# A change to a kernel

A Trainium2 kernel in raw Bass. Each change is traced through the code before it is run; then its result is given, and at the end why.

## The inputs

From the reference program:

~~~python
D_MODEL = 1024
BATCH = 1
SEQ = 128
DEPTH = 2
DEC_BATCH = 1
DEC_SEQ = 256
PAST_LEN = 128
GRID_W = 64
N_MIXERS = 2
N_RWKV_LAYERS = (DEPTH + 1) // 2
N_NA_LAYERS = DEPTH // 2
HEAD_DIM = 64
N_HEADS = D_MODEL // HEAD_DIM
DECAY_LORA = 64
ICLR_LORA = 64
GATE_LORA = 128
WIN_ROWS = 8
WIN_COLS = 16
N_GROUPS = 4
EXPERTS_PER_GROUP = 4
N_EXPERTS = N_GROUPS * EXPERTS_PER_GROUP
TOP_K_IN_GROUP = 2
D_EXPERT = 256
N_MOD = 6
NORM_EPS = 1e-6
GN_EPS = 64e-5
ATTN_BLOCK = 128
kernel_name = 'bidir_rwkv7_natten_hmoe_step'
~~~

The reference program's inputs, by name, type and shape:

~~~text
x_prompt: float32 [1, 128, 1024]
x_sample: float32 [1, 256, 1024]
c: float32 [1, 1024]
state_rwkv: float32 [1, 1, 2, 16, 64, 64]
cache_na_k: float32 [1, 1, 128, 16, 64]
cache_na_v: float32 [1, 1, 128, 16, 64]
c_ctx: float32 [1024]
norm_mix: float32 [2, 1024]
norm_ffn: float32 [2, 1024]
ada_w: float32 [2, 1024, 6144]
ada_b: float32 [2, 6144]
rwkv_mu: float32 [1, 6, 1024]
rwkv_w_r: float32 [1, 1024, 1024]
rwkv_w_k: float32 [1, 1024, 1024]
rwkv_w_v: float32 [1, 1024, 1024]
rwkv_w_o: float32 [1, 1024, 1024]
rwkv_w0: float32 [1, 2, 1024]
rwkv_w1: float32 [1, 2, 1024, 64]
rwkv_w2: float32 [1, 2, 64, 1024]
rwkv_a0: float32 [1, 2, 1024]
rwkv_a1: float32 [1, 2, 1024, 64]
rwkv_a2: float32 [1, 2, 64, 1024]
rwkv_g1: float32 [1, 1024, 128]
rwkv_g2: float32 [1, 128, 1024]
rwkv_k_k: float32 [1, 1024]
rwkv_k_a: float32 [1, 1024]
rwkv_r_k: float32 [1, 16, 64]
rwkv_lnx_g: float32 [1, 1024]
rwkv_lnx_b: float32 [1, 1024]
na_w_qkv: float32 [1, 1024, 3072]
na_w_o: float32 [1, 1024, 1024]
na_rpb: float32 [1, 16, 15, 31]
moe_w_grp: float32 [2, 1024, 4]
moe_b_grp: float32 [2, 4]
moe_w_exp: float32 [2, 1024, 16]
moe_b_exp: float32 [2, 16]
moe_w1: float32 [2, 16, 1024, 256]
moe_w3: float32 [2, 16, 1024, 256]
moe_w2: float32 [2, 16, 256, 1024]
final_norm: float32 [1024]
~~~

## The kernel

This version passes the check below. Parts that the changes do not touch are left out, as marked.

~~~python
from contextlib import ExitStack
import numpy as np
import concourse.bass as bass
from concourse import mybir
F32 = mybir.dt.float32
BF16 = mybir.dt.bfloat16
I32 = mybir.dt.int32
ALU = mybir.AluOpType
ACT = mybir.ActivationFunctionType
AX = mybir.AxisListType
P = 128
D = 1024
DC = D // P
# ... lines 14 to 16 left out
H, HD = 16, 64
NS = 6
PIECE = 2048
NE, DE = 16, 256
# ... lines 21 to 33 left out
GRID, ROWS = 64, LAT // 64
WIN_C = 16
BIG = 1e30
V_NMIX, V_NFFN, V_FIN, V_C, V_CCTX, V_MU, V_KK, V_KA, V_RK = 0, 16, 32, 40, 48, 56, 104, 112, 120
# ... lines 38 to 40 left out
S_Y, S_PF, S_PB, S_AF, S_AB, S_R, S_K, S_V, S_NKK = range(9)
NSLAB = 9
def constants():
    s = np.arange(P)
    same = (s[:, None] // HD) == (s[None, :] // HD)
    out = {
        "c_ident": np.eye(P),
        "c_block": same * 1.0,
# ... lines 49 to 57 left out
    reset = np.ones((P, NT, P + 1))
# ... lines 59 to 74 left out
    out["c_lower"] = np.tile(np.tril(np.ones((16, 16)), -1).reshape(1, 256), (P, 1))
# ... lines 76 to 88 left out
    out["c_count"] = np.concatenate([np.tile(s, (P, 1)), s[:, None] + P * np.arange(2 * NT) + 1,
                                     np.tile(BT * np.arange(1.0, THRESHOLDS + 1), (P, 1)),
                                     np.tile([float(b) for pair in PAIR for b in pair] + [-1.0], (P, 1))], 1)
    return {k: np.ascontiguousarray(v, dtype=np.float32) for k, v in out.items()}
class Kernel:
    def __init__(self, nc, a, ctx):
# ... lines 95 to 102 left out
        self.ws = sb("ws", [P, 2 * 4864])
        self.ident = sb("ident", [P, P])
        self.mean = sb("mean", [P, 1])
        self.vec = sb("vec", [P, NV])
# ... lines 107 to 128 left out
        self.side = [self.slab[:, i, D:D + PIECE] for i in (S_PB, S_AF, S_K, S_V, S_NKK, S_PF)]
# ... lines 130 to 137 left out
    def sem(self, name):
        self.phase_sems.append(self.nc.alloc_semaphore(name=name))
        return self.phase_sems[-1]
# ... lines 141 to 148 left out
    def act3(self, s):
        return self.slab[:, s, 0:DC * T].rearrange("p (c t) -> p c t", c=DC)
# ... lines 151 to 156 left out
def add_pieces(k):
# ... lines 158 to 182 left out
    def experts(layer):
        return [block_piece(n, layer, b) for s, pair in enumerate(PAIR) if s != SIDE
                for n in ("moe_w1", "moe_w3", "moe_w2") for b in pair if b < NE]
# ... lines 186 to 196 left out
    slot, before = n % NS, n - NS
# ... lines 198 to 200 left out
        sem, value = k.used[before]
# ... lines 202 to 219 left out
def phase_inputs(k):
    nc, a = k.nc, k.a
    consts_in, vec_in, x_in = k.sem("consts_in"), k.sem("vec_in"), k.sem("x_in")
# ... lines 223 to 226 left out
    x3 = k.act3(S_Y)
# ... lines 228 to 232 left out
    def _(block):
# ... lines 234 to 243 left out
        def _(act):
            load_tokens(k, act, xt, x_in)
# ... lines 246 to 251 left out
            c2 = k.vec[:, V_C:V_C + 16].rearrange("p (s c) -> p c s", s=2)
# ... lines 253 to 263 left out
        def _(pe):
# ... lines 265 to 272 left out
            pe.wait_ge(x_in, 32)
# ... lines 274 to 280 left out
        def _(dve):
            dve.wait_ge(vec_t, 1)
            nc.vector.tensor_copy(k.vec[:], vp).then_inc(vec_ok, 1)
            dve.wait_ge(vec_ok, 1)
            nc.vector.tensor_scalar(k.omka[:], k.vec[:, V_KA:V_KA + 8], -1.0, 1.0, ALU.mult, ALU.add).then_inc(x_half, 1)
            mu = k.vec[:, V_MU:V_MU + 6 * DC]
# ... lines 287 to 297 left out
class Norm:
    ACT_PART, POOL_PART, DVE_PART = (0, 2, 4, 6), (1, 3, 5), (7,)
    SQ = 5000
    def __init__(self, k, name, x_slab, h_slab, tmp_slab, v_gain, mod_at, banks):
# ... lines 302 to 305 left out
        self.x, self.h, self.tmp = k.act3(x_slab), k.act3(h_slab), k.act3(tmp_slab)
        self.gain = k.vec[:, v_gain:v_gain + DC]
# ... lines 308 to 337 left out
    def take_root(self, act, sums):
        act.wait_ge(self.summed, sums)
        self.k.nc.scalar.activation(self.root, self.ms, ACT.Sqrt, bias=self.k.eps[:]).then_inc(self.rooted, 1)
# ... lines 341 to 349 left out
    def scale(self, dve):
# ... lines 351 to 357 left out
    def shift_act(self, act, part):
        act.wait_ge(self.gained, 1)
        for c in part:
            act.wait_ge(self.scaled, c + 1)
            for s, (t0, t1) in enumerate(((0, CTX), (CTX, T))):
                self.k.nc.scalar.activation(self.h[:, c, t0:t1], self.tmp[:, c, t0:t1], ACT.Identity,
                                            bias=self.k.mod[:, self.mod_at + c, s:s + 1], scale=self.gs[:, c, s:s + 1]).then_inc(self.moved, 1)
    def shift_on(self, eng, ops, part):
        eng.wait_ge(self.gained, 1)
        for c in part:
# ... lines 368 to 376 left out
def phase_ada(k):
# ... lines 378 to 384 left out
    squares = k.act3(S_AF)
    @k.block()
    def _(block):
# ... lines 388 to 425 left out
        def _(dve):
# ... lines 427 to 432 left out
            norm.scale(dve)
            dve.wait_ge(turned, 1)
            bias = k.vec[:, V_ADAB:V_ADAB + 16].rearrange("p (g t) -> p g t", g=4)
            nc.vector.tensor_tensor(k.mod[:, 0:16, :].rearrange("p (g t) s -> p g t s", g=4), acc,
                                    bias.unsqueeze(3).to_broadcast([P, 4, 4, 2]), ALU.add).then_inc(added, 1)
# ... lines 438 to 440 left out
def phase_rwkv_project(k):
# ... lines 442 to 447 left out
    h, both = k.act3(S_PF), k.act3(S_PB)
    MU = [0, 1, 4, 5, 2, 3]
    mix = [k.act3(i) for i in (S_AF, S_AB, S_Y, S_AF, S_AB, S_AF)]
    FREE = [0, 0, 0, 8, 9, 11]
    r3, k3, v3 = k.act3(S_R), k.act3(S_K), k.tok3(S_V)
# ... lines 453 to 464 left out
    def _(block):
        @block.vector
        def _(dve):
            add_sides(0, 4)
            dve.wait_ge(step, 6)
            for i, mu in enumerate(MU):
                for c in range(DC):
# ... lines 472 to 475 left out
                    nc.vector.scalar_tensor_tensor(mix[i][:, c, :], both[:, c, :], k.vec[:, V_MU + 8 * mu + c:V_MU + 8 * mu + c + 1],
# ... lines 477 to 578 left out
            nc.scalar.activation(k.sgate[:], bank(DC + 2)[:, 0:T], ACT.Sigmoid).then_inc(read_out, 1)
            prepare(5)
            o = DC + 3
            for c in range(DC):
                act.wait_ge(proj, o + 1)
                nc.scalar.copy(k3[:, c, :], bank(o)[:, 0:T]).then_inc(read_out, 1)
                o += 1
            for j in range(4):
                for n in range(NT):
                    act.wait_ge(proj, o + 1)
                    nc.scalar.copy(v3[:, n, 256 * j:256 * j + 256], bank(o)[:, 0:256]).then_inc(read_out, 1)
                    o += 1
            act.wait_ge(zero_out, 80)
            act.wait_ge(tables_in, 80)
RATES_T, RESET, NORMS, MIDS = 1024, 5888, 6280, 6432
STATE = (2048, 6912)
ADA = [(0, j) for j in range(4, 12)] + [(1, j) for j in range(12)]
ADA_SLOTS = (5, 0, 1, 2)
def load_ada(k, eng, i):
    n, half = divmod(i, 2)
    layer, j = ADA[n]
    src = k.a["ada_w"][layer].rearrange("(c p) n -> p c n", p=P)[:, 4 * half:4 * half + 4, 512 * j:512 * j + 512]
    eng.dma_start(k.ring[:, ADA_SLOTS[i % 4], :].rearrange("p (c n) -> p c n", c=4), src).then_inc(k.ada_in[i % 4], 16)
def phase_scan(k):
    nc = k.nc
    WORDS = 4864
    k.taken += 1 + NS
    def pair(name):
        return [k.sem(f"scan_{name}{d}") for d in range(2)]
    exp_ar, exp_kb, exp_rest, staged, rate_ok, first_ok, tmp_ok, rest_ok = (pair(n) for n in ("exp_ar", "exp_kb", "exp_rest", "staged", "rate_ok", "first_ok", "tmp_ok", "rest_ok"))
    a_done, a_ok, t_done, t_ok, x_done, x_ok, xt_done, xt_ok = (
        pair(n) for n in ("a_done", "a_ok", "t_done", "t_ok", "x_done", "x_ok", "xt_done", "xt_ok"))
    r_done, r_ok, u_done, u_ok, y_done, y_ok = (pair(n) for n in ("r_done", "r_ok", "u_done", "u_ok", "y_done", "y_ok"))
    half_done, half_ok, late_done, u_all = (pair(n) for n in ("half_done", "half_ok", "late_done", "u_all"))
    khat_ok, kt_done, kt_ok, s_done, s_copied, s_out, s_step, s_ok = (
        pair(n) for n in ("khat_ok", "kt_done", "kt_ok", "s_done", "s_copied", "s_out", "s_step", "s_ok"))
    band_ok, band_out, x_in = (pair(n) for n in ("band_ok", "band_out", "x_in"))
    small_in, solved, z_ok, z_out = (k.sem("scan_" + n) for n in ("small_in", "solved", "z_ok", "z_out"))
    LV = len(LEVELS)
    TILE = [(0, 0), (1, 2), (2, 1)]
    SPREAD = [(c, e) for c in range(2) for e in range(2)]
    def at(step, q, per, local):
        return q * per + (4 * per * step + local)
    ROUNDS = [(step, q) for step in range(3) for q in range(4)]
    LAST = ROUNDS[-1]
    def place(r, d):
        return ROUNDS[r][1], TILE[ROUNDS[r][0]][d], r % 2
    ada_mul, ada_ok, sel_done, sel_ok, mod_ok = (k.sem("scan_" + n) for n in ("ada_mul", "ada_ok", "sel_done", "sel_ok", "mod_ok"))
    MOD_PAIRS = len(ADA) // 2
    z_done, z_read, scanned, mid_ok, centred = (pair(n) for n in ("z_done", "z_read", "scanned", "mid_ok", "centred"))
    kk_scaled, kk_ready, kk_squared, kk_summed, kk_floored, kk_rooted, kk_inverse, cast_done, nkk_ok, state_turned, state_ok, edges_ok, edge_zero = (
# ... lines 630 to 636 stand in the diff
    rate_in = [k.ws[:, RATES_T + T * i:RATES_T + T * i + T] for i in range(2)]
    lora = k.slab[:, S_Y, 0:2 * D]
    reset = k.ws[:, RESET:RESET + NT * (P + 1)]
    norm2, norm, inverse = (k.ws[:, NORMS + 48 * i:NORMS + 48 * i + 48] for i in range(3))
    mid = [k.ws[:, MIDS + 24 * d:MIDS + 24 * d + 24] for d in range(2)]
    state = [k.ws[0:HD, at:at + D] for at in STATE]
    k3, kk, sq = k.act3(S_K), k.act3(S_NKK), k.act3(S_AF)
    sums = k.psum[:, 1, T:T + 48]
    def z_bank(d, i):
        return k.psum[:, 4 * d + 3 * (i % 2), 0:T]
    def norms_of(v, b):
        return v[:, 6 * BATCH[b][0]:6 * BATCH[b][1]]
    class Dir:
        def __init__(self, d):
            w = k.ws[:, WORDS * d:WORDS * (d + 1)]
            lent = k.ring[:, 3 + d, :]
            self.ars, self.kbs = [], []
            for x in (w, lent):
                self.ars.append(x[:, 0:512].rearrange("p (c g t) -> p c g t", c=2, g=2))
                self.kbs.append(x[:, 512:1024].rearrange("p (g c t) -> p g c t", g=2, c=2))
            self.tmp = lent[:, 1024:1280].rearrange("p (c t) -> p c t", c=2)
            self.rate = lent[:, 1280:1536].rearrange("p (c t) -> p c t", c=2)
            self.s = self.s_ctx = lent[:, 1536:1664].rearrange("p (c n) -> p c n", c=2)
            self.s0 = lent[:, 1664:1792].rearrange("p (c n) -> p c n", c=2)
            self.square = lent[0:64, 1792:2048].rearrange("p (i j) -> p i j", i=16)
            self.ak = w[:, 1024:2048].rearrange("p (e c g t) -> p e c g t", e=2, c=2, g=2)
            self.ab = w[:, 2048:3072].rearrange("p (e c g t) -> p e c g t", e=2, c=2, g=2)
            self.x = w[:, 3072:3584].rearrange("p (u t) -> p u t", u=4)
            self.kt = w[:, 3072:3584].rearrange("p (g c f) -> p g c f", g=2, c=2)
            self.xt = w[:, 3584:4096].rearrange("p (u t) -> p u t", u=4)
            self.t1 = w[:, 4096:4352].rearrange("p (u n) -> p u n", u=4)
            self.r = self.t1
            self.u = w[:, 4352:4608].rearrange("p (u n) -> p u n", u=4)
            self.band = lent[:, 1280:1536].rearrange("p (u n) -> p u n", u=4)
            self.v = w[:, 4608:4864].rearrange("p (c e n) -> p c e n", c=2, e=2)
            self.rows = w[:, 4096:4608]
            self.p = k.p4((S_PF, S_PB)[d])
            self.a = k.act3((S_AF, S_AB)[d])
            self.bank = 4 * d
            self.w_end = (k.epe, k.ep0)[d][:, d]
            self.w_mid = (k.ep0, k.epe)[d][:, d]
            self.late = slice(64, 128) if d == 0 else slice(0, 64)
            self.early = slice(0, 64) if d == 0 else slice(64, 128)
            spots = k.a["bands"][d].rearrange("(u n) -> u n", u=4)
            self.band_rows = [spots[:, 4160 * h:4160 * h + 4096].rearrange("u (s n) -> s u n", n=64) for h in range(2)]
            inverses = [k.a["inverses"][(i + d) % 2, d] for i in range(2)]
            self.z_rows = [z.rearrange("(u n) -> u n", u=4)[:, 0:P * P].rearrange("u (s t) -> s u t", t=P) for z in inverses]
        def halves(self, x, level):
            return x.rearrange("p u (b h m) -> p u b h m", h=2, m=1 << level)
    D2 = [Dir(0), Dir(1)]
    small, solution, solution_t = D2[0].square, D2[1].square, k.solution_t[:].rearrange("p (i j) -> p i j", i=16)
# ... lines 688 to 693 left out
    def _(block):
        @block.tensor
        def _(pe):
# ... lines 697 to 704 left out
            def pairs(b, odd, g, done):
                for c in range(2):
                    for e in range(2):
                        rows = slice(64 * e, 64 * e + 64)
# ... lines 709 to 712 left out
            def bands(r, part):
                odd = r % 2
                if part:
                    pe.wait_ge(band_half, r + 1)
                for d, b in enumerate(D2):
                    if part == 0:
                        pe.wait_ge(first_ok[d], 2 * r + 2)
                    for c in range(2):
                        for e in range(2):
                            h = (e + part) % 2
                            rows, toks = slice(64 * e, 64 * e + 64), slice(64 * h, 64 * h + 64)
# ... lines 724 to 726 left out
                last.then_inc((band_half, band_done)[part], 1)
            def modulate(m):
                for n in (2 * m, 2 * m + 1):
                    to_rows = slice(2, 34) if n % 2 == 0 else slice(0, 32)
# ... lines 731 to 744 left out
            def rates_in(lo, hi):
                for i in range(lo, hi):
# ... lines 747 to 750 left out
                    for d in range(2):
                        rows = slice(HD * d, HD * d + HD)
# ... lines 753 to 778 left out
            for part in range(2):
                bands(0, part)
# ... lines 781 to 798 left out
            for step, q in ROUNDS:
# ... lines 800 to 809 left out
                if r == 0:
                    for d in range(2):
                        pe.wait_ge(band_ok[d], 1)
                    for part in range(2):
                        bands(1, part)
                for d, b in enumerate(D2):
# ... lines 816 to 819 left out
                    if d == 1:
                        for n in range(2):
                            pe.wait_ge(band_ok[n], min(r + 2, len(ROUNDS)))
                    pairs(b, odd, 0, a_done[d])
                for i, l in enumerate(LEVELS):
                    for d, b in enumerate(D2):
                        if i == 0:
                            pe.wait_ge(x_in[d], 32 * r + 32)
# ... lines 828 to 830 left out
                        for u in range(4):
                            last = nc.tensor.matmul(k.psum[:, b.bank, 64 * u:64 * u + 64], b.ab[:, u // 2, u % 2, 0, :],
# ... lines 833 to 854 left out
                if step:
                    for d, b in enumerate(D2):
                        for c, e in SPREAD:
                            rows = slice(64 * e, 64 * e + 64)
# ... lines 859 to 871 left out
                def y_values(d):
# ... lines 873 to 875 left out
                    for c, e in SPREAD:
                        rows = slice(64 * e, 64 * e + 64)
                        nc.tensor.matmul(k.psum[rows, b.bank + 3 * e, P * c:P * c + P], b.v[:, c, e, :], b.ak[:, e, c, 1, :],
                                         start=c == 0, stop=False)
                def y_state(d):
                    b = D2[d]
                    for c, e in SPREAD:
                        rows = slice(64 * e, 64 * e + 64)
# ... lines 884 to 888 left out
                for u in range(4):
                    for d, b in enumerate(D2):
                        last = nc.tensor.matmul(k.psum[b.late, b.bank + 1, 64 * u:64 * u + 64], b.ab[b.early, u // 2, u % 2, 0, b.late],
# ... lines 892 to 918 left out
                if r + 2 < len(ROUNDS):
                    bands(r + 2, 0)
                for d, b in enumerate(D2):
                    for c, e in SPREAD:
                        rows = slice(64 * e, 64 * e + 64)
                        out = k.psum[rows, b.bank + 3 * e, P * c:P * c + P]
                        last = nc.tensor.matmul(out, b.u[:, 2 * e + c, :], b.ab[:, e, c, 1, :], start=False, stop=c == 1)
                    last.then_inc(y_done[d], 1)
                if r + 2 < len(ROUNDS):
# ... lines 928 to 931 left out
        def _(act):
            def exps(d, q, n, odd, which):
# ... lines 934 to 937 left out
                for i in which:
                    dst, sign = ((ar[:, :, 0, :], -1), (ar[:, :, 1, :], -1), (kb[:, 0, :, :], 1))[i]
                    nc.scalar.activation(dst, ins[i], ACT.Exp, scale=DECAY * (sign if d == 0 else -sign)).then_inc((exp_ar, exp_rest, exp_kb)[i][d], 1)
# ... lines 941 to 952 left out
            def sigmoids(lo, hi):
                for i in range(lo, hi):
                    kind, c = Z[i]
                    for d, b in enumerate(D2):
                        act.wait_ge(z_done[d], i + 1)
                        if kind == 0:
                            nc.scalar.activation(b.p[:, c, :, 1:P + 1], z_bank(d, i).rearrange("p (n t) -> p n t", n=NT), ACT.Sigmoid,
                                                 bias=k.vec[:, V_W0 + 8 * d + c:V_W0 + 8 * d + c + 1]).then_inc(z_read[d], 1)
                        else:
                            nc.scalar.activation(b.a[:, c, :], z_bank(d, i), ACT.Sigmoid,
                                                 bias=k.vec[:, V_A0 + 8 * d + c:V_A0 + 8 * d + c + 1]).then_inc(z_read[d], 1)
# ... lines 964 to 978 left out
            for d, b in enumerate(D2):
                act.wait_ge(centred[d], 3)
                nc.scalar.activation(k.ep0[:, d, :, :], b.p[:, :, :, 0], ACT.Exp, scale=DECAY).then_inc(edges_ok, 1)
                nc.scalar.activation(k.epe[:, d, :, :], b.p[:, :, :, P], ACT.Exp, scale=-DECAY).then_inc(edges_ok, 1)
# ... lines 983 to 987 left out
            for step, q in ROUNDS:
                odd = q % 2
                r = 4 * step + q
                if (step, q) != LAST:
                    for d in range(2):
                        if r:
                            act.wait_ge(y_done[d], r)
# ... lines 995 to 1008 left out
                for d, b in enumerate(D2):
                    act.wait_ge(r_done[d], r + 1)
                    nc.scalar.copy(b.r.rearrange("p (e c) n -> p e (c n)", e=2), k.psum[:, b.bank:b.bank + 2, 0:P]).then_inc(r_ok[d], 1)
                    if r + 2 < len(ROUNDS):
                        exps(d, *place(r + 2, d), (0,))
                for d, b in enumerate(D2):
                    act.wait_ge(u_done[d], r + 1)
                    nc.scalar.copy(b.u.rearrange("p u n -> p (u n)"), k.psum[:, b.bank + 2, 0:256]).then_inc(u_ok[d], 1)
                    if r + 2 < len(ROUNDS):
# ... lines 1018 to 1024 left out
                if r + 2 < len(ROUNDS):
                    band_copy(r + 2)
        @block.vector
        def _(dve):
            def scaled_ar(d, r):
                q, n, odd = place(r, d)
                ar = D2[d].ars[odd]
                nkk = k.act3(S_NKK)[:, bass.ds(2 * q, 2), bass.ds(P * n, P)]
                dve.wait_ge(exp_ar[d], r + 1)
                nc.vector.tensor_tensor(ar[:, :, 0, :], ar[:, :, 0, :], nkk, ALU.mult).then_inc(first_ok[d], 1)
            def scaled_kb(d, r):
# ... lines 1036 to 1038 left out
                if r == 1:
                    dve.wait_ge(rate_late[d], 1)
# ... lines 1041 to 1043 left out
            def scaled_rest(d, q, n, odd, r):
# ... lines 1045 to 1047 left out
                res, key = (k.act3(i)[:, bass.ds(2 * q, 2), toks] for i in (S_R, S_K))
                dve.wait_ge(exp_rest[d], r + 1)
                nc.vector.tensor_tensor(ar[:, :, 1, :], ar[:, :, 1, :], res, ALU.mult).then_inc(rest_ok[d], 1)
                for c in range(2):
                    nc.vector.tensor_scalar(b.tmp[:, c, :], b.a[:, bass.ds(2 * q + c, 1), toks].squeeze(1),
                                            k.vec[:, bass.ds(2 * q + (V_KA + c), 1)], k.omka[:, bass.ds(2 * q + c, 1)],
# ... lines 1054 to 1059 left out
            def masked(r, d, i):
# ... lines 1061 to 1063 left out
                dst = (b.ab, b.ak)[i].rearrange("p e c g t -> p (e c) g t")
                for part, cols in ((slice(0, P), b.late), (b.early, b.early)):
                    mask = k.causal[part, d, :, cols].unsqueeze(1).to_broadcast([part.stop - part.start, 4, 2, 64])
                    nc.vector.tensor_tensor(dst[part, :, :, cols], src[part, :, :, cols], mask, ALU.mult).then_inc(a_ok[d], 1)
            def scans(lo, hi):
                for c in range(lo, hi):
                    for d in range(2):
                        p = k.slab[:, (S_PF, S_PB)[d], :].rearrange("p (c t) -> p c t", c=DC)
                        dve.wait_ge(z_read[d], Z.index((0, c)) + 1)
                        nc.vector.tensor_tensor_scan(p[:, c, :], reset, p[:, c, :], 0.0, ALU.mult, ALU.add).then_inc(scanned[d], 1)
            def centre(b, ways=(0, 1)):
                lo, hi = (NT * c for c in CENTRES[b])
                for d in ways:
                    p = k.slab[:, (S_PF, S_PB)[d], :].rearrange("p (n t) -> p n t", t=P + 1)[:, lo:hi, :]
                    dve.wait_ge(scanned[d], CENTRES[b][1])
                    nc.vector.tensor_copy(mid[d][:, lo:hi], p[:, :, P // 2]).then_inc(mid_ok[d], 1)
                for d in ways:
                    p = k.slab[:, (S_PF, S_PB)[d], :].rearrange("p (n t) -> p n t", t=P + 1)[:, lo:hi, :]
# ... lines 1082 to 1096 left out
            for c in range(*BATCH[0]):
                nc.vector.tensor_scalar(kk[:, c, :], k3[:, c, :], k.vec[:, V_KK + c:V_KK + c + 1], None, ALU.mult).then_inc(kk_scaled, 1)
# ... lines 1099 to 1125 left out
            for d, b in enumerate(D2):
                nc.vector.memset(b.ak[b.late, :, :, :, b.early], 0.0).then_inc(y_ok[d], 1)
                nc.vector.memset(b.ab[b.late, :, :, :, b.early], 0.0).then_inc(y_ok[d], 1)
# ... lines 1129 to 1133 left out
            for d, b in enumerate(D2):
# ... lines 1135 to 1138 left out
                nc.vector.tensor_tensor(b.rate, k.act3(S_NKK)[:, bass.ds(2 * q, 2), toks], b.a[:, bass.ds(2 * q, 2), toks],
                                        ALU.mult).then_inc(rate_late[d], 1)
                scaled_ar(d, 1)
                scaled_kb(d, 1)
            for step, q in ROUNDS:
# ... lines 1144 to 1165 left out
                ahead = r + 2 < len(ROUNDS)
# ... lines 1167 to 1192 left out
                for d, b in enumerate(D2):
                    n = TILE[step][d]
                    dve.wait_ge(y_done[d], r + 1)
                    if step == 0 and d == 1:
                        dve.wait_ge(y_ok[0], 2 * r + 4)
                    for e in range(2):
                        rows = slice(64 * e, 64 * e + 64)
                        y = k.act3(S_Y)[rows, bass.ds(2 * q, 2), P * n:P * n + P]
# ... lines 1201 to 1207 left out
            bias = k.vec[:, V_ADAB + 16:V_ADAB + 96].unsqueeze(2).to_broadcast([P, 80, 2])
            nc.vector.tensor_tensor(late, late, bias, ALU.add).then_inc(mod_ok, 1)
        @block.gpsimd
        def _(pool):
            def rates(d, r):
                b, (q, n, _) = D2[d], place(r, d)
                toks = bass.ds(P * n, P)
                nc.gpsimd.tensor_tensor(b.rate, k.act3(S_NKK)[:, bass.ds(2 * q, 2), toks], b.a[:, bass.ds(2 * q, 2), toks],
# ... lines 1216 to 1229 left out
                pool.wait_ge(solved, SOLVE * r + 28)
                if r:
                    pool.wait_ge(z_out, 32 * r)
                lower = k.lower[:].rearrange("p (i j) -> p i j", i=16)
                nc.gpsimd.tensor_tensor(solution, small, lower, ALU.mult).then_inc(solved, 1)
                nc.gpsimd.tensor_tensor(solution_t, small.rearrange("p i j -> p j i"), lower.rearrange("p i j -> p j i"),
                                        ALU.mult).then_inc(solved, 1)
                pool.wait_ge(solved, SOLVE * r + 30)
                for x in (solution, solution_t):
                    nc.gpsimd.memset(x.rearrange("p i j -> p (i j)")[:, 0:256:17], 1.0).then_inc(z_ok, 1)
            def squares(lo, hi):
                for c in range(lo, hi):
                    if c < BATCH[0][1]:
                        pool.wait_ge(kk_scaled, c + 1)
                    else:
                        nc.gpsimd.tensor_scalar(kk[:, c, :], k3[:, c, :], k.vec[:, V_KK + c:V_KK + c + 1], None, ALU.mult).then_inc(kk_ready, 1)
                        pool.wait_ge(kk_ready, c - 1)
                    nc.gpsimd.tensor_tensor(sq[:, c, :], kk[:, c, :], kk[:, c, :], ALU.mult).then_inc(kk_squared, 1)
            squares(0, 5)
            pool.wait_ge(nkk_ok, 2)
            for d in range(2):
                pool.wait_ge(z_read[d], 4)
                rates(d, 0)
            squares(5, DC)
            solve(0)
            pool.wait_ge(nkk_ok, DC)
            for d in range(2):
                pool.wait_ge(z_read[d], len(Z))
            pool.wait_ge(state_ok, 2)
            for step, q in ROUNDS:
                odd = q % 2
                r = 4 * step + q
                for d, b in enumerate(D2):
                    n = TILE[step][d]
                    pool.wait_ge(y_ok[d], 2 * r + 2)
                    nc.gpsimd.tensor_copy(b.v.rearrange("p c e n -> p (c e n)"),
                                          k.tok3(S_V)[:, n, bass.ds(256 * q, 256)]).then_inc(staged[d], 1)
                    if step == 2:
                        pool.wait_ge(s_ok[d], 4)
                    nc.gpsimd.tensor_copy(b.s0, k.s0t[:, d, bass.ds(2 * q, 2), :]).then_inc(staged[d], 1)
                if step < 2:
                    for d, b in enumerate(D2):
                        n = TILE[step][d]
                        pool.wait_ge(a_done[d], 2 * r + 2)
                        w_end = b.w_end[:, bass.ds(2 * q, 2), n:n + 1].to_broadcast([P, 2, P])
                        for g in range(2):
                            nc.gpsimd.tensor_tensor(b.kbs[odd][:, g, :, :], b.kbs[odd][:, g, :, :], w_end, ALU.mult).then_inc(khat_ok[d], 1)
                if r + 2 < len(ROUNDS):
                    for d in range(2):
                        pool.wait_ge(first_ok[d], 2 * r + 4)
                        pool.wait_ge(band_out[d], 32 * r + 64)
# ... lines 1281 to 1286 stand in the diff
            def fetch_small(r):
                for d, b in enumerate(D2):
                    sp.wait_ge(band_ok[d], r + 1)
                    for h in range(2):
                        sp.dma_start(b.band_rows[h], b.band[64 * h:64 * h + 64]).then_inc(band_out[d], 16)
                for d in range(2):
                    sp.wait_ge(band_out[d], 32 * r + 32)
                sp.dma_start(small, band_blocks).then_inc(small_in, 16)
            def store_inverse(r):
                sp.wait_ge(z_ok, 2 * r + 2)
                if r:
                    for d in range(2):
                        sp.wait_ge(x_in[d], 32 * r)
                for i, z in enumerate((solution, solution_t)):
                    sp.dma_start(z_blocks[i], z).then_inc(z_out, 16)
            def load_inverse(r):
                sp.wait_ge(z_out, 32 * r + 32)
                for d, b in enumerate(D2):
                    if r:
                        sp.wait_ge(late_done[d], r)
                    sp.dma_start(b.xt, b.z_rows[1]).then_inc(x_in[d], 16)
                for d, b in enumerate(D2):
                    if r and r <= 8:
                        sp.wait_ge(s_done[d], r)
                    sp.dma_start(b.x, b.z_rows[0]).then_inc(x_in[d], 16)
            for i in range(4):
                load_ada(k, sp, i)
            fetch_small(0)
            store_inverse(0)
            load_inverse(0)
            for step, q in ROUNDS:
                r = 4 * step + q
                if (step, q) != LAST:
                    fetch_small(r + 1)
                    for i in range(4 * r + 4, min(4 * r + 8, 2 * len(ADA))):
                        sp.wait_ge(ada_mul, i - 3)
                        load_ada(k, sp, i)
                    store_inverse(r + 1)
                    load_inverse(r + 1)
                if step == 0:
                    for d, b in enumerate(D2):
                        sp.wait_ge(s_copied[d], q + 1)
# ... lines 1329 to 1334 stand in the diff
            for d in range(2):
                sp.wait_ge(s_out[d], 128)
def residual(k, dve, x, c, acc, gate_at, sem):
    for s, (t0, t1) in enumerate(((0, CTX), (CTX, T))):
        k.nc.vector.scalar_tensor_tensor(x[:, c, t0:t1], acc[:, t0:t1], k.mod[:, gate_at + c, s:s + 1], x[:, c, t0:t1],
                                         ALU.mult, ALU.add).then_inc(sem, 1)
def phase_rwkv_out(k):
# ... lines 1342 to 1351 stand in the diff
    cast = k.ws[0:H, 1160:1160 + D].rearrange("h (c p) -> h c p", c=DC)
    var, root, rstd = (k.ws[0:H, 2200 + T * i:2200 + T * i + T] for i in range(3))
    omka2 = k.ws[:, 130:138]
    y, sq, tb = k.act3(S_Y), k.act3(S_PF), k.act3(S_PB)
    norm, router_in = Norm(k, "ffn0", S_AB, S_Y, S_PF, V_NFFN, 24, (3, 4)), k.sem("ffn0_router_in")
    af, ab, r3, k3, v3, xt, x = (k.act3(S_AF), k.act3(S_AB), k.act3(S_R), k.act3(S_K), k.tok3(S_V), k.tok3(S_NKK), k.act3(S_AB))
    @k.block()
# ... lines 1359 to 1365 stand in the diff
                nc.tensor.matmul(k.psum[:, c % 2, 0:T], ones, y[:, c, :], start=True, stop=True).then_inc(mean_done, 1)
            for c in range(DC):
                pe.wait_ge(bonus_t, c + 1)
                if c >= 2:
                    pe.wait_ge(bonus_read, c - 1)
                nc.tensor.matmul(k.psum[:, 3 + c % 2, 0:T], ones, tb[:, c, :], start=True, stop=True).then_inc(bonus_done, 1)
            for c in range(DC):
                if c >= 2:
                    pe.wait_ge(bonus_ok, c - 1)
                for n in range(NT):
                    last = nc.tensor.transpose(k.psum[:, 5 + c % 2, P * n:P * n + P], v3[:, n, P * c:P * c + P], k.ident[:])
                last.then_inc(vt_done, 1)
            for c in range(DC):
                pe.wait_ge(y_squared, c + 1)
                last = nc.tensor.matmul(k.psum[0:H, 2, 0:T], k.headsum[:, H - 2 - 2 * c:2 * H - 2 - 2 * c], sq[:, c, :], start=c == 0, stop=c == DC - 1)
            last.then_inc(var_done, 1)
            pe.wait_ge(x_in, 32)
            for c in range(DC):
                if c >= 2:
                    pe.wait_ge(x_read, c - 1)
                else:
                    pe.wait_ge(bonus_read, 8)
                for n in range(NT):
                    last = nc.tensor.transpose(k.psum[:, 3 + c % 2, P * n:P * n + P], xt[:, n, P * c:P * c + P], k.ident[:])
                last.then_inc(x_turned, 1)
            pe.wait_ge(rstd_ok, 1)
            pe.wait_ge(cast_in, 16)
            g2 = take_piece(k, pe, first)
            for c in range(DC):
                if c >= 2:
                    pe.wait_ge(y_scaled, c - 1)
                else:
                    pe.wait_ge(less_mean, 8)
                nc.tensor.matmul(k.psum[:, c % 2, 0:T], cast[:, c, :], rstd, start=True, stop=True).then_inc(rs_done, 1)
                if c >= 2:
                    pe.wait_ge(y_gated, c - 1)
                nc.tensor.matmul(k.psum[:, (7, 2)[c % 2], 0:T], g2[:, P * c:P * c + P], k.sgate[:], start=True, stop=True).then_inc(g_done, 1)
            k.used[first] = (g_done, 8)
            for o in range(DC):
                if o % 2 == 0:
                    w = piece_cols(take_piece(k, pe, first + 1 + o // 2))
                if o < 2:
                    pe.wait_ge(bonus_ok, 8)
                else:
                    pe.wait_ge(o_read, 2 * (o - 1))
                for c in range(DC):
                    pe.wait_ge(y_gated, c + 1)
                    last = nc.tensor.matmul(k.psum[:, 5 + o % 2, 0:T], w[:, c, P * (o % 2):P * (o % 2) + P], y[:, c, :],
                                            start=c == 0, stop=c == DC - 1)
                last.then_inc(o_done, 1)
                k.used[first + 1 + o // 2] = (o_done, o + 1)
            pe.wait_ge(x_read, 8)
            norm.mean_of_total(pe)
# ... lines 1419 to 1425 stand in the diff
            load_piece(k, sp, first + 17, first + 17)
            load_piece(k, sp, first + 18, first)
            sp.wait_ge(y_gated, 8)
            load_router(k, 0, sp, router_in)
            load_side(k, sp, 0, range(5))
            for n in range(first + 13, first + 17):
                load_piece(k, sp, n, first)
# ... lines 1433 to 1448 stand in the diff
            for c in range(DC):
                act.wait_ge(x_turned, c + 1)
                nc.scalar.copy(x[:, c, :], k.psum[:, 3 + c % 2, 0:T]).then_inc(x_read, 1)
            for c in range(DC):
                act.wait_ge(y_scaled, c + 1)
                nc.scalar.activation(y[:, c, :], y[:, c, :], ACT.Identity, bias=k.vec[:, V_LB + c:V_LB + c + 1],
                                     scale=k.vec[:, V_LG + c:V_LG + c + 1]).then_inc(y_affine, 1)
            norm.warm_root()
            for o in range(DC):
                act.wait_ge(o_read, 2 * o + 2)
                norm.square(act, o)
            norm.take_root(act, 1)
            norm.shift_act(act, Norm.ACT_PART)
        @block.vector
        def _(dve):
            nc.vector.tensor_scalar(omka2, k.omka[:], 2.0, None, ALU.mult).then_inc(omka2_ok, 1)
            dve.wait_ge(omka2_ok, 1)
# ... lines 1466 to 1474 stand in the diff
                nc.vector.scalar_tensor_tensor(tb[:, c, :], r3[:, c, :], k.vec[:, V_RK + c:V_RK + c + 1], tb[:, c, :],
                                               ALU.mult, ALU.mult).then_inc(bonus_t, 1)
            for c in range(DC):
                dve.wait_ge(vt_done, c + 1)
                dve.wait_ge(bonus_read, c + 1)
                nc.vector.tensor_tensor(af[:, c, :], af[:, c, :], k.psum[:, 5 + c % 2, 0:T], ALU.mult).then_inc(bonus_ok, 1)
            dve.wait_ge(var_done, 1)
            nc.vector.tensor_scalar(var, k.psum[0:H, 2, 0:T], 1.0 / HD, GN_EPS, ALU.mult, ALU.add).then_inc(var_eps, 1)
            dve.wait_ge(var_root, 1)
            nc.vector.reciprocal(rstd, root).then_inc(rstd_ok, 1)
            for c in range(DC + 1):
                if c < DC:
                    dve.wait_ge(rs_done, c + 1)
                    nc.vector.tensor_tensor(y[:, c, :], y[:, c, :], k.psum[:, c % 2, 0:T], ALU.mult).then_inc(y_scaled, 1)
                if c:
                    b = c - 1
                    dve.wait_ge(y_affine, b + 1)
                    nc.vector.tensor_tensor(y[:, b, :], y[:, b, :], af[:, b, :], ALU.add).then_inc(y_bonus, 1)
                    dve.wait_ge(g_done, b + 1)
                    dve.wait_ge(y_bonus, b + 1)
                    nc.vector.tensor_tensor(y[:, b, :], y[:, b, :], k.psum[:, (7, 2)[b % 2], 0:T], ALU.mult).then_inc(y_gated, 1)
            dve.wait_ge(x_read, 8)
            norm.gains()
            for o in range(DC):
                dve.wait_ge(o_done, o + 1)
                residual(k, dve, x, o, k.psum[:, 5 + o % 2, 0:T], 16, o_read)
                if o >= 2:
                    norm.add(dve, o - 1)
            norm.add(dve, DC - 1)
            norm.invert(dve)
            norm.scale(dve)
            norm.shift_on(dve, nc.vector, Norm.DVE_PART)
def load_router(k, layer, eng, sem):
    a = k.a
    w, bias = k.ws[:, ROUTER_W:ROUTER_W + DC * 32].rearrange("p (c n) -> p c n", c=DC), k.ws[:, 160:180]
    eng.dma_start(k.ws[:, ROUTER_W + DC * 32:ROUTER_W + DC * 32 + 20], a["c_fold"]).then_inc(sem, 16)
    for n, lo, hi in (("grp", 0, 4), ("exp", 4, 20)):
        eng.dma_start(w[:, :, lo:hi], a["moe_w_" + n][layer].rearrange("(c p) n -> p c n", p=P)).then_inc(sem, 16)
        eng.dma_start(bias[:, lo:hi], a["moe_b_" + n][layer].partition_broadcast(P)).then_inc(sem, 16)
    eng.dma_start(k.ws[:, 180:192], a["c_order"]).then_inc(sem, 16)
    eng.dma_start(k.ws[:, 1024:1024 + P + 2 * NT + THRESHOLDS + 2 * PAIRS], a["c_count"]).then_inc(sem, 16)
def phase_router(k, layer, h_slab):
    nc, a = k.nc, k.a
    names = ("padded", "part_done", "part_ok", "logit_done", "logit_ok", "step", "group", "exps", "rows_turned", "rows_read", "rows_out",
             "chosen", "ranked", "rank_ok", "placed", "listed", "top_ok")
    (padded, part_done, part_ok, logit_done, logit_ok, step, group, exps, rows_turned, rows_read, rows_out,
     chosen, ranked, rank_ok, placed, listed, top_ok) = (k.sem(f"router{layer}_{n}") for n in names)
    h, rows = k.act3(h_slab), k.tok3(S_R)
    w = k.ws[:, ROUTER_W:ROUTER_W + DC * 32].rearrange("p (c n) -> p c n", c=DC)
    fold = k.ws[:, ROUTER_W + DC * 32:ROUTER_W + DC * 32 + 20]
    partial = k.ws[:, ROUTER_W + 300:ROUTER_W + 300 + T]
    bias, order = k.ws[:, 160:180], k.ws[:, 180:192].rearrange("p (n j) -> p n j", n=NT)
# ... lines 1527 to 1553 left out
    both, ones = k.ones16[:, P:P + NT * NE], k.ones16[:, 0:P]
# ... lines 1555 to 1561 left out
    def _(block):
# ... lines 1563 to 1570 left out
        def _(pe):
# ... lines 1572 to 1592 left out
            for n in range(NT):
                for m in range(n + 1):
                    nc.tensor.matmul(k.psum[:, 7, NE * n:NE * n + NE], k.causal[:, 0, 0, :] if m == n else ones,
                                     both[:, NE * m:NE * m + NE], start=m == 0, stop=m == n)
            for m in range(NT):
                last = nc.tensor.matmul(k.psum[:, 7, 3 * NE:4 * NE], ones, both[:, NE * m:NE * m + NE], start=m == 0, stop=m == NT - 1)
# ... lines 1599 to 1616 left out
        def _(pool):
            nc.gpsimd.memset(w[:, :, 20:32], 0.0).then_inc(padded, 1)
            nc.gpsimd.memset(ones, 1.0).then_inc(chosen, 1)
# ... lines 1620 to 1622 left out
        def _(dve):
# ... lines 1624 to 1635 left out
            nc.vector.tensor_tensor(lg, k.psum[:, 1, 0:NT * 20].rearrange("p (n j) -> p n j", n=NT),
                                    bias.unsqueeze(1).to_broadcast([P, NT, 20]), ALU.add).then_inc(logit_ok, 1)
# ... lines 1638 to 1698 left out
ROUTER_W = 6400
WHERE_AT, POS_AT, LAST_AT = 7200, 7220, 7620
WEIGHT_AT = 1192
def phase_moe(k, layer, x_slab, name, v_gain, mod_at):
    nc, a = k.nc, k.a
    first = k.taken
    ringed = [(s, kind, g) for s, pair in enumerate(PAIR) if s != SIDE for kind in range(3) for g, b in enumerate(pair) if b < NE]
    k.taken += len(ringed)
    names = ("gathered0", "gathered1", "y_out0", "y_out1", "turned", "turn_read", "h_done", "silu_ok", "hid_ok", "flipped", "flip_ok",
             "y_done", "y_half0", "y_half1")
    gathered0, gathered1, y_out0, y_out1, turned, turn_read, h_done, silu_ok, hid_ok, flipped, flip_ok, y_done, y_half0, y_half1 = (
# ... lines 1710 to 1716 left out
    x = k.act3(x_slab)
# ... lines 1718 to 1754 left out
    def _(block):
        @block.tensor
        def _(pe):
# ... lines 1758 to 1790 left out
            def outer(s):
# ... lines 1792 to 1796 left out
                for half in range(2):
# ... lines 1798 to 1802 left out
                    last.then_inc(y_done, 1)
                for g in groups(s):
                    spent(s, 2, g, (y_done, 2 * s + 2))
# ... lines 1806 to 1885 left out
        def _(act):
# ... lines 1887 to 1895 left out
            for s in range(PAIRS):
# ... lines 1897 to 1903 left out
                act.wait_ge(y_done, 2 * s + 1)
# ... lines 1905 to 1917 left out
        def _(dve):
# ... lines 1919 to 1929 left out
            for s in range(PAIRS):
# ... lines 1931 to 1941 left out
                if s >= 2:
                    dve.wait_ge(y_done, 2 * s - 2)
                nc.vector.tensor_copy(turned_hid[s % 2].rearrange("q (f s) -> q f s", f=2)[:, :, 0:n],
                                      k.psum[:, 4, 256 * (s % 2):256 * (s % 2) + 256].rearrange("q (f s) -> q f s", f=2)[:, :, 0:n]).then_inc(flip_ok, 1)
                dve.wait_ge(y_done, 2 * s + 2)
# ... lines 1947 to 1962 left out
            if mod_at is not None:
                norm.scale(dve)
# ... lines 1965 to 1967 left out
def phase_qkv(k):
# ... lines 1969 to 1976 left out
    h, q3, k3, v3 = k.act3(S_Y), k.act3(S_PF), k.act3(S_PB), k.tok3(S_V)
# ... lines 1978 to 1982 left out
    bias = slabs[:, 0:H * 6 * GRID].rearrange("p (h e n) -> p h e n", h=H, e=6)
# ... lines 1984 to 1988 left out
    def _(block):
# ... lines 1990 to 2026 left out
        def _(act):
# ... lines 2028 to 2033 left out
            for half in range(2):
                for e in range(6):
                    row = e + 5 - half
                    src = bass.AP(tensor=a["scratch"].tensor, offset=row * P, ap=[[1, GRID], [15 * P, H], [1, GRID]])
                    act.dma_start(bias[64 * half:64 * half + 64, :, e, :], src).then_inc(bias_in, 16)
# ... lines 2039 to 2050 left out
        def _(dve):
# ... lines 2052 to 2056 left out
            for g in range(4):
                part = bias[:, 4 * g:4 * g + 4].rearrange("p h e n -> p (h e) n")
                nc.vector.tensor_tensor(part, part, cap.unsqueeze(1).to_broadcast([P, 24, GRID]), ALU.min).then_inc(capped, 1)
            dve.wait_ge(kc_done, 1)
            nc.vector.tensor_copy(kc.rearrange("p c t -> p (c t)").rearrange("p (b n) -> p b n", b=2), k.psum[:, 6:8, :]).then_inc(kc_ok, 1)
def phase_attention(k):
# ... lines 2063 to 2065 left out
    q3, k3, v3, ot = k.act3(S_PF), k.act3(S_PB), k.tok3(S_V), k.act3(S_Y)
    slabs = k.slab[:, S_R:S_K + 1, :].rearrange("p s n -> p (s n)")
    bias = slabs[:, 0:H * 6 * GRID].rearrange("p (h n) -> p h n", h=H)
# ... lines 2069 to 2072 left out
    CTX_TOP, SELF_TOP = (0, 2, 4, 5), (1, 3)
# ... lines 2074 to 2093 left out
    def _(block):
        @block.tensor
        def _(pe):
            def scores(c, t):
                if c:
                    pe.wait_ge(e_ok, EXPS * (c - 1) + (6, EXPS)[t])
                toks = slice(CTX + P * t, CTX + P * t + P)
                for lo, keys in ((0, k3[:, c, CTX:T]), (LAT, kc[:, c, :])):
                    for e in range(2):
                        rows = slice(64 * e, 64 * e + 64)
                        last = nc.tensor.matmul(score_bank(e, t)[:, lo:lo + keys.shape[-1]], q3[rows, c, toks], keys[rows, :],
                                                start=True, stop=True)
                if t == 0:
                    for e in range(2):
                        rows = slice(64 * e, 64 * e + 64)
# ... lines 2109 to 2130 left out
            def values(c):
# ... lines 2132 to 2135 left out
                for j, v in enumerate((v3[:, 1, :], v3[:, 2, :], v_ctx)):
                    for e in range(2):
                        rows = slice(64 * e, 64 * e + 64)
                        nc.tensor.matmul(k.psum[rows, 6 + c % 2, 0:LAT], v[:, P * c + 64 * e:P * c + 64 * e + 64], turned(c, e, j),
                                         start=j == 0, stop=j == 2)
                for e in range(2):
                    rows = slice(64 * e, 64 * e + 64)
# ... lines 2143 to 2168 left out
        def _(act):
            def exps(c, u):
# ... lines 2171 to 2175 left out
                nc.scalar.activation(probs(c, e, t)[:, 0:LAT], probs(c, e, t)[:, 0:LAT], ACT.Exp, bias=top, scale=-1.0,
                                     accum_out=stats(c, 16 + u, 1)).then_inc(e_ok, 1)
                nc.scalar.activation(probs(c, e, t)[:, LAT:LK], score_bank(e, t)[:, LAT:LK], ACT.Exp, bias=top,
                                     accum_out=stats(c, 20 + u, 1)).then_inc(e_ok, 1)
                if t == 0:
                    nc.scalar.activation(probs_ctx(c, e), score_bank(e, 0)[:, LK:LK + CTX], ACT.Exp,
                                         bias=stats(c, SELF_TOP[e], 1), accum_out=stats(c, 24 + e, 1)).then_inc(e_ok, 1)
# ... lines 2183 to 2198 left out
        def _(dve):
# ... lines 2200 to 2208 left out
            def lat_maxima(c, u):
# ... lines 2210 to 2213 left out
                nc.vector.tensor_tensor_reduce(probs(c, e, t)[:, 0:LAT], score_bank(e, t)[:, 0:LAT], bias[:, 2 * c + e, lo:lo + LAT],
# ... lines 2215 to 2244 left out
def phase_na_out(k):
# ... lines 2246 to 2249 left out
    ot, x = k.act3(S_Y), k.act3(S_AB)
    norm, router_in = Norm(k, "ffn1", S_AB, S_Y, S_PF, V_NFFN + 8, 72, (0, 1)), k.sem("ffn1_router_in")
    @k.block()
    def _(block):
# ... lines 2254 to 2288 left out
        def _(dve):
# ... lines 2290 to 2297 left out
            norm.scale(dve)
            norm.shift_on(dve, nc.vector, Norm.DVE_PART)
def phase_store(k, y_slab, out_slab):
    nc = k.nc
    turned, read_out, stored = (k.sem("store_" + n) for n in ("turned", "read", "stored"))
    y, out = k.act3(y_slab), k.tok3(out_slab)
# ... lines 2304 to 2373 left out
~~~

## The check

Each version is built for the chip and then run in the instruction-level simulator with its race detector on. The run must end, and the outputs must be finite and agree with the reference within bounds. A version can fail by a data race, a semaphore race, a deadlock, NaN or inf, wrong values, a read of memory that it has not written, or a refusal by the build. The simulator fills memory that was never written with NaN and refuses most reads of bytes that still belong to an earlier tile.

## Change 1, to the kernel above

~~~diff
--- before.py
+++ after.py
@@ -630,7 +630,8 @@
         k.sem("scan_" + n) for n in ("kk_scaled", "kk_ready", "kk_squared", "kk_summed", "kk_floored", "kk_rooted", "kk_inverse", "cast_done",
                                      "nkk_ok", "state_turned", "state_ok", "edges_ok", "edge_zero"))
     band_half, band_done = k.sem("scan_band_half"), k.sem("scan_band_done")
-    rate_late = pair("rate_late")
+    rate_late, rate_sums = pair("rate_late"), k.sem("scan_rate_sums")
+    block_in = k.sem("scan_block_in")
     BATCH = [(0, 2), (2, DC)]
     CENTRES = [(0, 2), (2, 4), (4, DC)]
     Z = [(kind, c) for lo, hi in BATCH for kind in range(2) for c in range(lo, hi)]
@@ -1281,6 +1282,11 @@
                         rates(d, r + 2)
                 if (step, q) != LAST:
                     solve(r + 1)
+            sums_of_rates = k.act3(S_PB)
+            pool.wait_ge(exp_rest[1], len(ROUNDS))
+            for g in range(4):
+                part = slice(2 * g, 2 * g + 2)
+                nc.gpsimd.tensor_tensor(sums_of_rates[:, part, :], D2[0].a[:, part, :], D2[1].a[:, part, :], ALU.add).then_inc(rate_sums, 1)
         @block.sync
         def _(sp):
             new = k.a["new_state"][0, 0]
@@ -1329,6 +1335,10 @@
                         dst = new[d][4 * q:4 * q + 4].rearrange("(c e) i j -> e i c j", e=2)
                         for e in range(2):
                             sp.dma_start(dst[e], b.s_ctx[64 * e:64 * e + 64]).then_inc(s_out[d], 16)
+            for d in range(2):
+                sp.wait_ge(y_done[d], len(ROUNDS) - 1)
+            sp.dma_start(k.ws[:, 0:P], k.a["c_block"]).then_inc(block_in, 16)
+            sp.wait_ge(block_in, 16)
             sp.wait_ge(ada_mul, 2 * len(ADA))
             for n in range(k.taken, k.taken + 4):
                 load_piece(k, sp, n, n)
@@ -1342,10 +1352,10 @@
     nc = k.nc
     first = k.taken
     k.taken += 13
-    names = ("block_in", "cast_in", "x_in2", "rates_sum", "bonus_a", "bonus_b", "bonus_t", "mean_done", "less_mean", "y_squared",
+    names = ("cast_in", "x_in2", "bonus_a", "bonus_b", "bonus_t", "mean_done", "less_mean", "y_squared",
              "var_done", "var_eps", "var_root", "rstd_ok", "bonus_done", "bonus_read", "vt_done", "bonus_ok", "rs_done", "y_scaled",
              "y_affine", "y_bonus", "g_done", "y_gated", "x_turned", "x_read", "o_done", "o_read", "omka2_ok")
-    (block_in, cast_in, x_in, rates_sum, bonus_a, bonus_b, bonus_t, mean_done, less_mean, y_squared, var_done, var_eps, var_root,
+    (cast_in, x_in, bonus_a, bonus_b, bonus_t, mean_done, less_mean, y_squared, var_done, var_eps, var_root,
      rstd_ok, bonus_done, bonus_read, vt_done, bonus_ok, rs_done, y_scaled, y_affine, y_bonus, g_done, y_gated, x_turned, x_read,
      o_done, o_read, omka2_ok) = (k.sem("post_" + n) for n in names)
     ones = k.ws[:, 0:P]
@@ -1359,7 +1369,6 @@
     def _(block):
         @block.tensor
         def _(pe):
-            pe.wait_ge(block_in, 16)
             for c in range(DC):
                 if c >= 2:
                     pe.wait_ge(less_mean, c - 1)
@@ -1419,7 +1428,6 @@
             norm.broadcast(pe)
         @block.sync
         def _(sp):
-            sp.dma_start(ones, k.a["c_block"]).then_inc(block_in, 16)
             sp.dma_start(k.ws[0:H, 1160:1160 + D], k.a["c_headcast"]).then_inc(cast_in, 16)
             load_tokens(k, sp, xt, x_in)
             prefetch(k, sp, first - NS + 4, first)
@@ -1433,16 +1441,21 @@
             sp.wait_ge(router_in, 112)
         @block.gpsimd
         def _(pool):
-            for g in range(4):
-                nc.gpsimd.tensor_tensor(tb[:, 2 * g:2 * g + 2, :], af[:, 2 * g:2 * g + 2, :], ab[:, 2 * g:2 * g + 2, :], ALU.add).then_inc(rates_sum, 1)
             norm.shift_on(pool, nc.gpsimd, Norm.POOL_PART)
         @block.scalar
         def _(act):
+            def key_factor(c):
+                nc.scalar.activation(tb[:, c, :], tb[:, c, :], ACT.Identity, bias=omka2[:, c:c + 1],
+                                     scale=k.vec[:, V_KA + c:V_KA + c + 1]).then_inc(bonus_a, 1)
+            act.wait_ge(omka2_ok, 1)
+            key_factor(0)
             for c in range(DC):
+                if c + 1 < DC:
+                    key_factor(c + 1)
                 act.wait_ge(less_mean, c + 1)
                 nc.scalar.activation(sq[:, c, :], y[:, c, :], ACT.Square).then_inc(y_squared, 1)
+            for c in range(DC):
                 act.wait_ge(bonus_done, c + 1)
-                act.wait_ge(rates_sum, 4)
                 nc.scalar.copy(af[:, c, :], k.psum[:, 3 + c % 2, 0:T]).then_inc(bonus_read, 1)
             act.wait_ge(var_eps, 1)
             nc.scalar.activation(root, var, ACT.Sqrt).then_inc(var_root, 1)
@@ -1466,9 +1479,6 @@
             for c in range(DC):
                 dve.wait_ge(mean_done, c + 1)
                 nc.vector.scalar_tensor_tensor(y[:, c, :], k.psum[:, c % 2, 0:T], -1.0 / HD, y[:, c, :], ALU.mult, ALU.add).then_inc(less_mean, 1)
-                dve.wait_ge(rates_sum, c // 2 + 1)
-                nc.vector.tensor_scalar(tb[:, c, :], tb[:, c, :], k.vec[:, V_KA + c:V_KA + c + 1], omka2[:, c:c + 1],
-                                        ALU.mult, ALU.add).then_inc(bonus_a, 1)
                 dve.wait_ge(bonus_a, c + 1)
                 nc.vector.tensor_tensor(tb[:, c, :], tb[:, c, :], k3[:, c, :], ALU.mult).then_inc(bonus_b, 1)
                 dve.wait_ge(bonus_b, c + 1)
~~~

### Trace

**Step 1. Hunks in order.**
- Hunk 1 adds `rate_sums` and `block_in` as scan-phase semaphores.
- Hunk 2: at the end of its scan program GpSimd waits `exp_rest[1]` for 12, then writes act3(S_PB) with `D2[0].a + D2[1].a` (S_AF + S_AB), four times [128, 2, T].
- Hunk 3: after its round loop SP waits `y_done[d]` for 11, loads `c_block` into `k.ws[:, 0:P]`, and waits 16.
- Hunk 4 removes `block_in` and `rates_sum` from the names and the unpacking.
- Hunk 5 removes PE's `block_in` wait.
- Hunk 6 removes SP's `c_block` load.
- Hunk 7 removes the pool sums. ACT gains `key_factor(c)`; squares and bonus copies become two loops; the `rates_sum` wait goes.
- Hunk 8 removes DVE's `rates_sum` wait and its `tensor_scalar`.

**Step 2. Names.** Both lists lose `block_in` and `rates_sum` at matching positions: `cast_in, x_in2, bonus_a…` against `cast_in, x_in, bonus_a…`. No printed line still uses either name in `phase_rwkv_out`. `rate_sums` has no waiter printed; here, on GpSimd's `tensor_tensor`, an increment without a waiter harms nothing by itself. `rate_late, rate_sums = pair(...), k.sem(...)` unpacks properly.

**Step 3. Can the pool overwrite S_PB while it is still read?** S_PB holds `D2[1].p`, the scanned rates. Its readers are DVE's scan and centring, ACT's `ep0`/`epe` exponentials, and ACT's `exps` of kinds 0, 1 and 2 for d = 1. The new wait names only kind 1: `(exp_ar, exp_rest, exp_kb)[i]`. `scaled_rest` waits `exp_rest[d] >= r + 1`, so there is one increment per round and 12 is the last round, r = 11. The kind-1 read is closed. Kinds 0 and 2 for round 11 remain, and part of the issuing lines (995 to 1008, 1018 to 1024) is left out.

**Step 4. Kinds 0 and 2 without the missing lines.** Kind 0 of round 11 is issued at r = 9 by `exps(d, *place(r + 2, d), (0,))`. PE's `bands(11, 0)`, in round 9, waits `first_ok[d] >= 24`. `scaled_ar` increments that once per round; the second increment per round must be from `scaled_kb`, whose increment line is left out, but the factor of two in `2 * r + 2` matches it. So PE's bands of round 11 follow both exponentials of both directions. From there: ACT's `band_copy(11)`, then `band_ok`, then SP's `fetch_small(11)` storing the bands and loading `small` on `small_in`. Pool runs `solve(11)` at r = 10, which multiplies `small`, and that precedes the new wait in pool's program. The head of `solve`, with its wait on the loaded data, is left out, though its `solved` wait at `SOLVE * r + 28` shows that the solving comes first. Since `solution` must depend on the load of round 11, kinds 0 and 2 are ordered before the new writes.

The early readers (scans, centring, `ep0`, `epe`) precede the `exps` of round 11 through `centred`, and ScalarE is a strict FIFO by the Trainium skill's PSUM page. No round after 11 exists, so S_PB is dead.

**Step 5. Inputs of the sums.** S_AF and S_AB are written by the sigmoids, and pool has already waited `z_read[d] >= len(Z)`. `sq` also sits in S_AF, but the pool's squares end before its main loop. Other late users of `b.a` only read (`scaled_rest`, `rates`). GpSimd touches only SBUF here, each core its own partitions, and the four slices are disjoint: channels 0–1, 2–3, 4–5, 6–7. No wait is needed between them.

**Step 6. The DMA into `ws[:, 0:128]`.** `Dir(0)` takes `w = ws[:, 0:4864]`, and `ars[0]` is `w[:, 0:512]` as (c g t). Columns 0–127 are thus c = 0, g = 0 of `D2[0].ars[0]`. `place` gives `r % 2`, so this buffer serves rounds 0, 2, …, 10; round 11 uses `lent`. `y_done[0]` rises once a round on PE, so 11 means round 10 is finished. The PE reads of `ars[0]` (bands at round 8, pairs, state products) all sit before that matmul in PE order, and matmuls complete in program order by the TensorE page. Writers: the last `exps` kind 0 for an even round is round 10, issued at r = 8; DVE's `scaled_ar(10)` follows it and PE's bands wait on `first_ok`. Kind 1 and `scaled_rest` touch g = 1, columns 128–255. Other ws users (`mid` at 6432, `rows` at 4096, `state` at 2048 and 6912) lie elsewhere. Would `y_done >= 10` have been enough? By itself it would not; the constant is 11, which covers r = 10 exactly.

**Step 7. Does the SP wait stall the scan?** By then SP has left the round loop, so `load_inverse(11)` and the state stores are issued. PE can reach the end of round 10 without further SP work. The `ada_mul` wait and `load_piece` calls come later, as before; all ADA loads (40 halves, four a round) are issued inside the loop by r = 8. No cycle. Waiting 16 means the block has fully landed before SP leaves the phase.

**Step 8. Removed waits in the next phase.** PE reads `ones` at once. SP waited for `block_in` in scan, and the phase boundary must carry that. The body of `k.block` is left out; however, PE's first matmul here also reads `y`, written by DVE in scan, with no wait printed on it, and pool's `shift_on` ends its program with its consumers in the next phase. The boundary therefore orders engine work, including the pool sums. ACT's write of `af` and later of `x` (S_AB) now follows the pool read through the same boundary.

**Step 9. `key_factor` values.** Identity gives `tb * ka + omka2`, omka2 = 2·omka, the same formula as the removed `tensor_scalar`. Bias and scale are [128, 1] SBUF operands, legal for ACTIVATE. ACT waits `omka2_ok >= 1`. `bonus_a` rises in order c = 0…7, from ACT only; DVE waits c + 1 before multiplying by k3.

**Step 10. Deadlock in the new order.** ACT: factor 0, factor 1, wait `less_mean` 1, square 0; factor 2, wait 2; … factor 7, wait 7; wait 8. DVE at c needs `bonus_a` c + 1, whose factor is issued before ACT waits `less_mean` c + 1: at c = 4, factor 4 comes before the wait for 4, which DVE's c = 3 already gave. PE's mean at c = 7 needs `less_mean` 6, satisfied. PE's bonus at c = 2 needs `bonus_read` 1, which ACT gives after the eight squares; these need only `less_mean` 8. DVE's first loop never waits on bonus, so it reaches 8. Then the copies run: PE at c = 7 needs `bonus_read` 6. V transposes at c = 2 need `bonus_ok` 1, from DVE with `vt_done` 1 and `bonus_read` 1. The chain runs to the end.

**Step 11. PSUM.** Bonus banks 3 and 4 are rewritten only after `bonus_read` c - 1, and the x transposes after `bonus_read` 8. Banks 0 and 1 are untouched by the split. `sq` is in S_PF, apart from `tb`.

**Step 12. Forecast.** No fault is found. The riskiest new access is the pool's write over S_PB; `pool.wait_ge(exp_rest[1], len(ROUNDS))`, together with `solve(r + 1)` before it, closes it. What remains open is unseen: the heads of `exps` and `solve`, and the block boundary. A pass is expected.

Verdict before the run: it passes the check (chance of passing: 88 in 100).

### Result

The version passed the check. It also gave the right result on a Trainium2 chip.

## Why change 1 passed

A near version deadlocked:

~~~text
DeadlockException: Deadlock detected!
simulate(): machine quiescent with 49 timeline(s) still parked — deadlock:
  core 0 I-6663: parked on SemWait { wait: SyncWait { sync_type: semaphore, id: 119, ant_name: Some("post_less_mean"), wait_mode: sem_ge_imm, wait_value: Some(4), wait_reg: None }, receive_overhead_ns: 29 }
  core 0 I-6959: parked on SemWait { wait: SyncWait { sync_type: semaphore, id: 133, ant_name: Some("post_g_done"), wait_mode: sem_ge_imm, wait_value: Some(8), wait_reg: None }, receive_overhead_ns: 0 }
[cut]
~~~

From that version to this one:

~~~diff
--- before.py
+++ after.py
@@ -1455,4 +1455,5 @@
                 act.wait_ge(less_mean, c + 1)
                 nc.scalar.activation(sq[:, c, :], y[:, c, :], ACT.Square).then_inc(y_squared, 1)
+            for c in range(DC):
                 act.wait_ge(bonus_done, c + 1)
                 nc.scalar.copy(af[:, c, :], k.psum[:, 3 + c % 2, 0:T]).then_inc(bonus_read, 1)
~~~

The place that could most easily have broken is the ring of waits around the key factors. Change 1 moves the `bonus_a` increments from VectorE to ScalarE, and ScalarE also copies the bonus products, which PE forms only after all eight mean matmuls. The line that keeps this right is the second `for c in range(DC):` before `act.wait_ge(bonus_done, c + 1)`.

The near version lacks that line, so the bonus wait sits in the squares loop. ScalarE issues factors 0 and 1, squares chunk 0 and parks on `bonus_done` 1, leaving `bonus_a` at 2. VectorE raises `less_mean` to 3 at c = 2 and parks on `bonus_a` 3. PE's mean loop passes c = 4 (needs 3) and parks at c = 5 on `less_mean` 4, before any bonus matmul. The message prints that wait on `post_less_mean`, value 4 (I-6663); PE as its owner is likely. The `post_g_done` 8 wait is likely downstream of the stall.

With two loops ScalarE, once past `omka2_ok`, needs only `less_mean` until all eight factors are issued. In the earlier kernel VectorE made the factors itself from the `rates_sum` sums, so the ring did not exist. The rule, that a producer must not wait on something needing its own later output, comes from the code.

The trace in hindsight. The forecast was right. Step 10 decided it: factor c + 1 is issued ahead of each `less_mean` wait, and the bonus copies follow all the squares.

Step 10's "DVE's first loop never waits on bonus" is false as worded: it waits on `bonus_a` and `bonus_b`; `bonus_done` and `bonus_read` are absent. Step 6's "g=1, columns 128–255" is short: in (c g t), g = 1 is 128–255 and 384–511, both still clear of 0–127. Step 7's "all ADA loads (40 halves, four a round) are issued inside the loop" is false: `for i in range(4):` issues the first four ahead of the loop, which issues the other 36 by r = 8; its conclusion stands.

Step 4 rested on unseen code for the second `first_ok` increment and the head of `solve`; step 8 inferred the block boundary. The pass shows no race reported in the simulator on those lines; the chip run gave the right result, without proving every order.

To carry over. When a computation moves to another engine, trace that engine's in-order waits for one that depends, through the other engines, on values it has yet to produce; here, all factors are issued before the first bonus wait.
